# A change to a kernel

A Trainium2 kernel in raw Bass. Each change is traced through the code before it is run; then its result is given, and at the end why.

## The inputs

From the reference program:

~~~python
D_MODEL = 2048
BATCH = 1
SEQ = 512
DEPTH = 1
HEAD_DIM = D_MODEL // 16
A_HEADS = 6
A_KV_HEADS = 2
A_GROUP = A_HEADS // A_KV_HEADS
A_WINDOW = 128
B_HEADS = 6
B_PATTERNS = ((128, 1), (512, 4), (2048, 16))
M_HEADS = 4
MEM_LEN = 256
BLOCK = 128
REL_BUCKETS = 32
REL_MAX_EXACT = 16
REL_MAX_DISTANCE = 2048
D_FF = 5632
CONV_WIDTH = 3
EPS = 1e-6
NEG = -1e30
A_Q = A_HEADS * HEAD_DIM
A_KV = A_KV_HEADS * HEAD_DIM
B_W = B_HEADS * HEAD_DIM
M_W = M_HEADS * HEAD_DIM
MIX_WIDTH = A_Q + B_W + M_W
IN_COLS = A_Q + 2 * A_KV + 3 * B_W + M_W
REL_HEADS = A_HEADS + B_HEADS
kernel_name = "hybrid_swa_sink_dilated_mem_convffn"
_drawn_inputs = setup_inputs
def setup_inputs(seed: int = 0) -> dict:
    key = jax.random.key(seed)
    ks = jax.random.split(key, 20)
    f32 = jnp.float32
    def nrm(k, shape, scale):
        return jax.random.normal(k, shape, f32) * scale
    def gain(k, shape):
        return 1.0 + 0.05 * jax.random.normal(k, shape, f32)
    return {
        "x": nrm(ks[0], (BATCH, SEQ, D_MODEL), 1.0),
        "mem": nrm(ks[1], (BATCH, MEM_LEN, D_MODEL), 1.0),
        "rel_bias": nrm(ks[2], (REL_BUCKETS, REL_HEADS), 0.2),
        "g_mix_pre": gain(ks[3], (DEPTH, D_MODEL)),
        "w_in": nrm(ks[4], (DEPTH, D_MODEL, IN_COLS), D_MODEL ** -0.5),
        "a_sinks": nrm(ks[5], (DEPTH, A_HEADS), 0.5),
        "g_mem": gain(ks[6], (DEPTH, D_MODEL)),
        "w_mem_kv": nrm(ks[7], (DEPTH, D_MODEL, 2 * M_W), D_MODEL ** -0.5),
        "g_out": gain(ks[8], (DEPTH, MIX_WIDTH)),
        "w_out": nrm(ks[9], (DEPTH, MIX_WIDTH, D_MODEL), MIX_WIDTH ** -0.5),
        "g_mix_post": gain(ks[10], (DEPTH, D_MODEL)),
        "g_ffn_pre": gain(ks[11], (DEPTH, D_MODEL)),
        "w_up": nrm(ks[12], (DEPTH, D_MODEL, 2 * D_FF), D_MODEL ** -0.5),
        "conv_w": nrm(ks[13], (DEPTH, CONV_WIDTH, 2 * D_FF), CONV_WIDTH ** -0.5),
        "conv_b": nrm(ks[14], (DEPTH, 2 * D_FF), 0.01),
        "w_down": nrm(ks[15], (DEPTH, D_FF, D_MODEL), D_FF ** -0.5),
        "g_ffn_post": gain(ks[16], (DEPTH, D_MODEL)),
    }
def setup_inputs(seed=0):
    import zlib
    import numpy as np
    out = dict(_drawn_inputs(seed))
    spreads = {}
    factors = {'a_sinks': 8.0, 'conv_b': 6.922}
    for name, (base, spread) in spreads.items():
        noise = np.random.default_rng([zlib.crc32(name.encode()), seed]).standard_normal(out[name].shape)
        drawn = base * np.exp(spread * noise) if base else spread * noise
        out[name] = __import__('jax').numpy.asarray(drawn.astype(out[name].dtype))
    for name, factor in factors.items():
        out[name] = (out[name] * factor).astype(out[name].dtype)
    return out
~~~

## The kernel

This version passes the check below. Parts that the changes do not touch are left out, as marked.

~~~python
import math
from contextlib import ExitStack
import numpy as np
import concourse.bass as bass
from concourse import mybir
F32 = mybir.dt.float32
F32R = mybir.dt.float32r
BF16 = mybir.dt.bfloat16
ACT = mybir.ActivationFunctionType
ALU = mybir.AluOpType
AX = mybir.AxisListType
P = 128
D = 2048
S = 512
# ... lines 15 to 19 left out
A_HEADS, A_KV, B_HEADS, M_HEADS = 6, 2, 6, 4
# ... lines 21 to 32 left out
FT = FF // P
# ... lines 34 to 39 left out
BLK = 512
UNIT = 2048
QTR = UNIT // 4
RLEN = 640
# ... lines 44 to 52 left out
QK = KT // 2
HALF_S = S // 2
CHUNKS = FT // 2
N_PROD = 7
HPS = 2 * N_PROD
H_DOWN = CHUNKS * HPS
# ... lines 59 to 62 left out
FROM_B11, FROM_B21, FROM_T2, FROM_T1, FROM_T3, FROM_B22, FROM_T4 = range(N_PROD)
OP_A11, OP_A12, OP_S2, OP_S1, OP_S3, OP_S4, OP_A22 = range(N_PROD)
LEFT_OF = {P1: OP_A11, P2: OP_A12, P6: OP_S2, P5: OP_S1, P7: OP_S3, P3: OP_S4, P4: OP_A22}
LEFT_COUNT = (2, 4, 5, 6, 7, 8, 9)
# ... lines 67 to 104 left out
NB_MEM, NB_X, NB_A, NB_B, NB_M, NB_Y = 0, 1, 2, 3, 4, 5
# ... lines 106 to 126 left out
def yx_square(what, t, half=0):
    return SQ_YX + YX_SQUARES.index((what, t, half))
def yx_batch(what, t):
    return NB_Y + YX_NORMS.index((what, t))
# ... lines 131 to 189 left out
def build(nc, x, mem, rel_bias, g_mix_pre, w_in, a_sinks, g_mem, w_mem_kv, g_out, w_out,
# ... lines 191 to 202 left out
    with ExitStack() as ctx:
# ... lines 204 to 208 left out
        def sem(name):
            return ctx.enter_context(nc.semaphore(name))
# ... lines 211 to 225 left out
        raw = sb("raw", [P, 2, UNIT])
# ... lines 227 to 272 left out
        raw_q = [raw[:, i, :].rearrange("p (k n) -> p k n", n=2 * P) for i in range(2)]
        hp_raw = raw[:, :, :].rearrange("p s (h n) -> p (s h) n", h=2)
        ring = [ctx.enter_context(nc.psum_tensor(f"ring{i}", [P, BLK], F32)) for i in range(4)]
# ... lines 276 to 278 left out
        copies = nc.dram_tensor("copies", [A_HEADS + B_HEADS, P, RLEN], F32)
        x1_d = nc.dram_tensor("x1_d", [TT, P, D], F32)
        a_d = nc.dram_tensor("a_d", [FT, P, S], F32)
        raw_in = [sem(f"raw_in{i}") for i in range(2)]
        mem_in, x_in = [sem(f"mem_in{i}") for i in range(3)], [sem(f"x_in{t}") for t in range(TT)]
        gain_mem_in = sem("gain_mem_in")
        gain_in, bias_in, conv_in, sinks_in = sem("gain_in"), sem("bias_in"), sem("conv_in"), sem("sinks_in")
        bias_out, copied = sem("bias_out"), sem("copied")
        strip_a_in, strip_b_in = sem("strip_a_in"), sem("strip_b_in")
        x_again, g_in, out_done = sem("x_again"), sem("g_in"), sem("out_done")
        b_in = {n: [sem(f"b{n}_in{i}") for i in range(2)] for n in ("11", "21", "12", "22")}
        x1_out = [sem(f"x1_out{t}") for t in range(TT)]
        a_out = [sem(f"a_out{f}") for f in range(2)]
        stage_in = [sem(f"stage_in{i}") for i in range(7)]
        down_in = [sem(f"down_in{i}") for i in range(8)]
        x1_back, g_f_in = sem("x1_back"), sem("g_f_in")
        hi_done, lo_done, unit_used = sem("hi_done"), sem("lo_done"), sem("unit_used")
        acc_ready, acc_copied, acc_free = sem("acc_ready"), sem("acc_copied"), sem("acc_free")
        ident_ready = sem("ident_ready")
        gains_turned, gains_ready = sem("gains_turned"), sem("gains_ready")
        conv_turned, conv_ready = sem("conv_turned"), sem("conv_ready")
        bias_ready, bias_copied = sem("bias_ready"), sem("bias_copied")
        x_squared, mean0_ready = sem("x_squared"), sem("mean0_ready")
        squared, ms_ready, root_ready, rstd_ready = sem("squared"), sem("ms_ready"), sem("root_ready"), sem("rstd_ready")
        x_scaled, x_scaled_act, o_scaled = sem("x_scaled"), sem("x_scaled_act"), sem("o_scaled")
        h_scaled_act, h_scaled = sem("h_scaled_act"), sem("h_scaled")
        h_turned, h_ready = sem("h_turned"), sem("h_ready")
        sum_ready, left_hi, left_lo = sem("sum_ready"), sem("left_hi"), sem("left_lo")
        turned, turn_hi, turn_free = sem("turned"), sem("turn_hi"), sem("turn_free")
        scores_ready, biased, sink_put = sem("scores_ready"), sem("biased"), sem("sink_put")
        max_ready, exp_done = sem("max_ready"), sem("exp_done")
        probs_turned, probs_copied, rden_ready = sem("probs_turned"), sem("probs_copied"), sem("rden_ready")
# ... lines 311 to 317 stand in the diff
        a_hi_done, a_lo_done = sem("a_hi_done"), sem("a_lo_done")
        down_ready, f_kept, f_summed = sem("down_ready"), sem("f_kept"), sem("f_summed")
        f_squared, f_scaled, out_ready = sem("f_squared"), sem("f_scaled"), sem("out_ready")
        block = ctx.enter_context(nc.Block())
        def turn_bank(n):
            k = n - TURN_O
            if 0 <= k < 4:
                return ring[k]
            return side[1] if 4 <= k < 12 else side[n % 4]
        def wait_complete(eng, n):
            what, value = COMPLETE[n]
            eng.wait_ge(acc_ready if what == "acc" else unit_used, value)
        def gain_row(g):
            return g.rearrange("l (k p) -> (l k) p", p=P)
# ... lines 332 to 354 left out
            if kind == "B":
                return qk[:, 4 * (pr % 2) + 2 + j, b * P:(b + 1) * P]
            return qk[:, 4 * (pr % 2) + 2 + j, b * P:(b + 1) * P]
        def h_t(half, k0, n):
            return x_tok[:, 2 * half:2 * half + 2, k0 * P:(k0 + n) * P].rearrange("p t (k n) -> p k t n", n=P)
        def b11_at(c):
            return quarters[0] if c == 0 else quarters[(1, 3, 0)[c % 3]]
        def b21_at(c):
            return raw_q[1] if c == 0 else quarters[(0, 1, 3)[c % 3]]
        def t1_at(c):
            return quarters[1] if c == 0 else b11_at(c)
        def t2_at(c):
            return quarters[0] if c == 0 else raw_q[1]
        b12_at, b22_at = quarters[2], raw_q[0]
# ... lines 369 to 376 stand in the diff
                  FROM_T3: lambda c: b12_at, FROM_B22: lambda c: b22_at, FROM_T4: t2_at}[p](c)
            return at[:, :, f * P:(f + 1) * P]
        def down_source(d):
            if d < 4:
                return quarters[3 - d // 2][:, :, :].rearrange("p k n -> p (k n)")[:, d % 2 * 1024:d % 2 * 1024 + 1024]
            return hp_raw[:, d % 4, :]
        def down_sem(d):
            return (down_in[d], 16) if d < 4 else (down_in[4 + d % 4], 16 * (d // 4))
        def tile_at(i, lo):
            s = i if i < SLOTS else i - SLOTS
            return lefts[s // 4][lo][:, :, :].rearrange("p (s a) n -> p s (a n)", a=2)[:, s % 4, :]
        def stage_at(i):
            if i < 16:
                return quarters[0][:, :, :].rearrange("p (s a) n -> p s (a n)", a=2)[:, i % 4, :]
# ... lines 391 to 415 left out
        def _(sp):
            def rows(w, first, count, cols):
                return w[first:first + count * P, cols].rearrange("(k p) n -> p k n", p=P)
            def strips(u):
# ... lines 420 to 430 left out
                if 0 <= h < A_HEADS + B_HEADS:
                    if h == 0:
                        sp.wait_ge(copied, 16 * (A_HEADS + B_HEADS))
                    dst, near = (strip_a[:, h, :], 2 * P) if h < A_HEADS else (strip_b[:, h - A_HEADS, :], S)
                    src = bass.AP(tensor=copies, offset=h * P * RLEN + S - near + P - 1,
                                  ap=[[RLEN - 1, P], [1, near]])
                    sp.dma_start(dst, src).then_inc(strip_a_in if h < A_HEADS else strip_b_in, 16)
            def load(u, src, n, part=slice(None)):
                if u >= 2:
                    sp.wait_ge(lo_done, 4 * (u - 1))
                sp.dma_start(raw[:, u % 2, :].rearrange("p (k n) -> p k n", n=n)[:, :, part],
                             src).then_inc(raw_in[u % 2], 16)
# ... lines 443 to 492 left out
            for u in range(U_OUT, U_FFN):
                c, kk = (u - U_OUT) // 4, (u - U_OUT) % 4
                if u == U_OUT + 5:
                    sp.wait_ge(o_stored, N_TASKS)
                    load_b("11", 0, b11_at(0))
                if u == U_OUT + 7:
                    load_b("12", 0, b12_at)
# ... lines 500 to 503 left out
            load_b("21", 0, b21_at(0))
            for t in range(TT):
                sp.wait_ge(x1_ready, 2 * t + 2)
                sp.dma_start(x1_d[t], resid[:, t, :]).then_inc(x1_out[t], 16)
            sp.wait_ge(acc_free, 16)
            load_b("11", 1, b11_at(1))
            def spill(c):
                for f in range(2):
                    sp.wait_ge(prod_done, 2 * c + f + 1)
                    sp.dma_start(a_d[2 * c + f], c_val[:, f, :]).then_inc(a_out[f], 16)
            def load_down(d):
                q, j = d // K_HPS, d % K_HPS
                half, c = q // 4, q % 4
                k0 = half * HALF_TILES + 2 * j
                sp.dma_start(down_source(d).rearrange("p (k n) -> p k n", n=BLK),
                             rows(w_down_d, k0 * P, 2, slice(c * BLK, (c + 1) * BLK))).then_inc(down_sem(d)[0], 16)
# ... lines 520 to 526 stand in the diff
                    sp.wait_ge(c21_done, 2 * CHUNKS)
                else:
                    sp.wait_ge(a_lo_done, i - 2)
                sp.dma_start(stage_at(i), a_d[i]).then_inc(stage_sem(i)[0], 16)
            for c in range(CHUNKS):
                h = HPS * c
                more = c + 1 < CHUNKS
                if more:
                    sp.wait_ge(hp_lo_done, h + 8)
                    load_b("21", c + 1, b21_at(c + 1))
# ... lines 537 to 550 stand in the diff
                if more:
                    sp.wait_ge(hp_lo_done, h + 12)
                    load_b("22", c + 1, b22_at)
                    if c == 0:
                        sp.wait_ge(hp_lo_done, h + 14)
                        load_b("11", c + 2, b11_at(c + 2))
                else:
                    for i in range(4):
                        load_tile(i)
                    sp.wait_ge(hp_lo_done, h + 12)
                    load_down(4)
                    load_down(5)
                    sp.wait_ge(hp_lo_done, h + 14)
                    load_down(6)
# ... lines 565 to 567 left out
            for d in range(N_DOWN):
                if d + 8 < N_DOWN:
                    sp.wait_ge(hp_lo_done, H_DOWN + d + 5)
# ... lines 571 to 577 left out
                if d == 6:
                    spill(CHUNKS - 1)
# ... lines 580 to 582 left out
                if d == 43:
                    sp.wait_ge(hp_used, H_DOWN + 44)
                    sp.wait_ge(tapped, 4 * CHUNKS)
                    for f in range(2):
                        sp.wait_ge(a_out[f], 16 * CHUNKS)
                    for t in range(TT):
                        sp.wait_ge(x1_out[t], 16)
                        sp.dma_start((x1_ab, x1_cd)[t // 2][:, t % 2, :], x1_d[t]).then_inc(x1_back, 16)
                    for half, dst in enumerate((g_f0, g_f1)):
                        sp.dma_start(dst[:, :], g_ffn_post[:, half * D // 2:(half + 1) * D // 2]
                                     .to_broadcast([P, D // 2])).then_inc(g_f_in, 16)
            for t in range(TT):
                for half in range(2):
                    cols = slice(half * D // 2, (half + 1) * D // 2)
                    sp.wait_ge(out_ready, 2 * t + half + 1)
                    sp.dma_start(out_d[:, t, cols], facc[:, t, cols]).then_inc(out_done, 16)
            sp.wait_ge(out_done, 16 * 2 * TT)
        @block.gpsimd
        def _(pool):
            pool.memset(ident[:, :], 0.0).then_inc(ident_ready, 1)
# ... lines 603 to 608 stand in the diff
                if n > 0:
                    act.wait_ge(squared, n)
                act.activation(junk[:, 0:width], src, ACT.Square,
                               accum_out=ssq[:, ssq_col(n):ssq_col(n) + 1]).then_inc(squared, 1)
            def take_root(b, n=TT):
                act.wait_ge(ms_ready, b + 1)
                act.activation(root[:, b, 0:n], mean_sq[:, b, 0:n], ACT.Sqrt).then_inc(root_ready, 1)
            def split_hi(u, r):
                s = u % 2
                if r == 0:
                    act.wait_ge(raw_in[s], raw_count(u))
                    if u >= 2:
                        act.wait_ge(unit_used, u - 1)
                act.activation(w_hi[:, s, r * QTR:(r + 1) * QTR], raw[:, s, r * QTR:(r + 1) * QTR],
                               ACT.Copy).then_inc(hi_done, 1)
            def turn_to_hi(n, dst, gain):
                act.wait_ge(turned, n + 1)
                act.activation(dst, turn_bank(n)[:, 0:dst.shape[-1]], ACT.Copy,
                               scale=gain).then_inc(turn_hi, 1)
            def copy_acc(n):
                wait_complete(act, n)
                src, scale = ring[n % 4], 1.0
                if n < ACC_V:
                    c, t = n // 2, n % 2
                    dst, scale = (mk_tok, mv)[c][:, t, :], rstd[:, NB_MEM, t:t + 1]
                    act.wait_ge(rstd_ready, NB_MEM + 1)
                elif n < ACC_PAIR:
# ... lines 636 to 638 left out
                    dst = v_tok[:, t, c * BLK:(c + 1) * BLK]
                else:
                    i, j = (n - ACC_PAIR) // 2, n % 2
                    dst, scale = pair_place(i, j)
                    if scores_before(i):
                        act.wait_ge(scores_ready, scores_before(i))
                act.activation(dst, src[:, :], ACT.Copy, scale=scale).then_inc(acc_copied, 1)
            def exponentials(n):
# ... lines 647 to 649 left out
                if kind == "M":
                    act.wait_ge(probs_turned, n - 1)
                    src, dst = score_ps[score_bank(n)][:, 0:nk * P], probs[:, n % 2, 0:nk * P]
                else:
                    w = nk * P + (kind == "A")
                    src = dst = probs[:, n % 2, 0:w]
                act.activation(dst, src, ACT.Exp, bias=neg_max[:, n:n + 1],
                               accum_out=den[:, n:n + 1]).then_inc(exp_done, 1)
            def copy_probs(n):
# ... lines 659 to 663 left out
                act.activation(probs_t[:, n % 2, 0:nk * P], turn_ps[:, 0:nk * P],
                               ACT.Copy).then_inc(probs_copied, 1)
# ... lines 666 to 679 left out
            act.activation(gains[:, 0, :], side[3][:, 0:KT], ACT.Copy).then_inc(gains_ready, 1)
# ... lines 681 to 685 left out
            for u in range(U_FFN - 1):
                for r in range(4):
# ... lines 688 to 704 left out
                    if (u, r) in X_SCALE_AT:
                        t = X_SCALE_AT[u, r][1]
                        act.wait_ge(rstd_ready, NB_X + 1)
                        act.activation(x_tok[:, t, :], x_tok[:, t, :], ACT.Copy,
                                       scale=rstd[:, NB_X, t:t + 1]).then_inc(x_scaled_act, 1)
# ... lines 710 to 743 left out
            def scale_h(t, cols=slice(0, D)):
                b = yx_batch("x", t)
                act.wait_ge(rstd_ready, b + 1)
                act.activation(x_tok[:, t, cols], resid[:, t, cols], ACT.Copy,
                               scale=rstd[:, b, 0:1]).then_inc(h_scaled_act, 1)
            def hp_to_hi(h):
                c, p = h // HPS, h % HPS // 2
                if h < 4:
                    act.wait_ge(unit_used, U_FFN - 1 + h // 2)
                else:
                    act.wait_ge(hp_used, h - 3)
                if p == FROM_B11:
                    act.wait_ge(*b_landed("11", c))
                elif p == FROM_B21:
                    act.wait_ge(*b_landed("21", c))
# ... lines 759 to 766 stand in the diff
                act.wait_ge(hp_used, H_DOWN + d - 3)
                act.wait_ge(*down_sem(d))
                act.activation(hp_hi[:, d % 4, :], down_source(d), ACT.Copy).then_inc(hp_hi_done, 1)
            def tile_to_hi(i):
                act.wait_ge(*stage_sem(i))
                act.activation(tile_at(i, 0), stage_at(i), ACT.Copy).then_inc(a_hi_done, 1)
            def h_from_psum(half, k):
                m = 8 * half + k // 2
                act.wait_ge(h_turned, m + 1)
                act.activation(x_tok[:, 2 * half:2 * half + 2, k * P:(k + 1) * P],
# ... lines 777 to 784 stand in the diff
                act.wait_ge(unit_used, U_FFN if op == OP_A12 else U_FFN - 2)
                left_to_hi(lefts[op][0][:, 4 * batch:4 * batch + 4, :].rearrange("p k (t n) -> p k t n", t=2),
                           h_t(0, k0, 4))
            y_square(0)
            take_root(yx_batch("y", 0), 1)
            y_square(1)
            x1_square(0, 0)
            take_root(yx_batch("y", 1), 1)
            x1_square(0, 1)
            take_root(yx_batch("x", 0), 1)
            x1_square(1, 0)
            y_square(2)
            take_root(yx_batch("y", 2), 1)
            x1_square(1, 1)
# ... lines 799 to 821 left out
            def begin_conv(c, val, f):
# ... lines 823 to 833 left out
                act.activation((c_gate, c_val)[val][:, f, :], (u_gate, u_val)[val][:, f, :], ACT.Identity,
                               bias=conv[:, 3, col:col + 1], scale=conv[:, 2, col:col + 1]).then_inc(conv_begun, 1)
# ... lines 836 to 838 left out
            def snap(c, i, f):
                if i < 3:
# ... lines 841 to 843 left out
                    dst = snaps[:, i, f, :]
                else:
                    if c > 0:
                        act.wait_ge(tapped, 4 * (c - 1) + 3 + f)
                    else:
                        act.wait_ge(left_lo, LEFT_COUNT[-1])
                    dst = u_val[:, f, 0:HALF_S]
                act.activation(dst, ring[f][:, 0:HALF_S], ACT.Copy).then_inc(snap_done, 1)
            def sum_to_hi(op):
                if op == OP_S2:
                    act.wait_ge(sum_ready, 2)
                    src = s2_val[:, :, :]
                elif op == OP_S1:
                    act.wait_ge(sum_ready, 1)
                    src = s1_val[:, :, :]
                elif op == OP_S3:
                    act.wait_ge(sum_ready, 3)
                    act.wait_ge(x1_out[0], 16)
                    src = h_t(0, 0, QK)
                elif op == OP_S4:
                    act.wait_ge(sum_ready, 4)
                    src = h_t(0, QK, QK)
                else:
                    act.wait_ge(left_lo, LEFT_COUNT[OP_S4])
                    src = h_t(1, QK, QK)
# ... lines 869 to 875 stand in the diff
                if c < CHUNKS:
                    p, f = s // 2, s % 2
                    if p in (P1, P6, P5, P3):
                        snap(c, (P1, P6, P5, P3).index(p), f)
                    if c == 0 and s == 1:
                        for k in range(QK):
                            h_from_psum(1, k)
                    if c == 0 and s == 2:
                        for k in range(QK, KT):
                            h_from_psum(1, k)
                if w + 4 < H_DOWN:
                    hp_to_hi(w + 4)
                elif w + 4 < H_DOWN + N_DOWN:
                    down_to_hi(w + 4 - H_DOWN)
                if c == 0:
                    if s == 2:
                        sum_to_hi(OP_S2)
                        sum_to_hi(OP_S1)
                    if s == 3:
                        sum_to_hi(OP_S3)
                        sum_to_hi(OP_S4)
                    if s == 4:
                        sum_to_hi(OP_A22)
                if 0 < c <= CHUNKS:
                    if s == 0:
# ... lines 901 to 906 stand in the diff
                    if s == 13:
                        begin_conv(c, 0, 0)
                for i in tiles_at.get(w, []):
                    tile_to_hi(i)
                if kept_at(w) is not None:
                    q, t = kept_at(w)
                    if q < 4:
                        if q == 0 and t == 0:
                            act.wait_ge(a_lo_done, 16)
                            act.wait_ge(hp_lo_done, H_DOWN + 4)
                        act.wait_ge(hp_used, H_DOWN + K_HPS * (q + 1))
                        act.activation(facc[:, t, q * BLK:(q + 1) * BLK], f_bank(q, t)[:, :],
                                       ACT.Copy).then_inc(f_kept, 1)
                    elif q < N_Q - 1:
# ... lines 921 to 927 left out
            for t in range(TT):
                f_square(12 + t, t, 3)
                take_root(NB_F + t, 1)
        @block.vector
        def _(dve):
            def rstd_batch(b, src, n, width):
                dve.tensor_scalar(mean_sq[:, b, 0:n], src, 1.0 / width, EPS, ALU.mult,
                                  ALU.add).then_inc(ms_ready, 1)
                dve.wait_ge(root_ready, b + 1)
                dve.reciprocal(rstd[:, b, 0:n], root[:, b, 0:n]).then_inc(rstd_ready, 1)
                dve.wait_ge(rstd_ready, b + 1)
            def split_lo(u, r):
                s = u % 2
                dve.wait_ge(hi_done, 4 * u + r + 1)
# ... lines 942 to 971 stand in the diff
                                         in1=hi.bitcast(F32), op0=ALU.mult,
                                         op1=ALU.subtract).then_inc(turn_free, 1)
            def softmax_in(n):
                kind, h, b = TASKS[n]
                k0, nk = key_blocks(kind, b)
                w = nk * P
                dve.wait_ge(scores_ready, n + 1)
                src = score_ps[score_bank(n)][:, 0:w]
                if kind != "M":
                    if n >= 2:
                        dve.wait_ge(probs_turned, n - 1)
                    if kind == "A":
                        strip = strip_a[:, h, 2 * P - w:2 * P]
                        dve.tensor_copy(probs[:, n % 2, w:w + 1], sinks[:, h:h + 1]).then_inc(sink_put, 1)
# ... lines 986 to 988 left out
                    dst = probs[:, n % 2, 0:w]
                    dve.tensor_tensor(dst, src, strip, ALU.add).then_inc(biased, 1)
                    dve.wait_ge(biased, n + 1)
                    src = probs[:, n % 2, 0:w + (kind == "A")]
                dve.tensor_reduce(neg_max[:, n:n + 1], src, AX.X, ALU.max,
                                  negate=True).then_inc(max_ready, 1)
            def store(n):
# ... lines 996 to 999 left out
                dve.tensor_scalar(resid[:, b, head * HD:(head + 1) * HD],
                                  value_ps[:, 0:HD], rden[:, n:n + 1], None,
                                  ALU.mult).then_inc(o_stored, 1)
# ... lines 1003 to 1010 left out
            def scale_group(group):
# ... lines 1012 to 1014 left out
                for t in range(TT):
                    o = resid[:, t, head0 * HD:(head0 + heads) * HD]
                    dve.tensor_scalar(o, o, rstd[:, batch, t:t + 1], None, ALU.mult).then_inc(o_scaled, 1)
# ... lines 1018 to 1022 left out
            for u in range(U_FFN - 1):
                for r in range(4):
# ... lines 1025 to 1042 left out
                    if (u, r) == (U_MEM + 4, 3):
                        dve.wait_ge(x_in[TT - 1], 16)
                        dve.tensor_tensor_reduce(out=scrap, in0=x_tok[:, TT - 1, :], in1=x_tok[:, TT - 1, :],
                                                 scale=1.0, scalar=0.0, op0=ALU.mult, op1=ALU.add,
# ... lines 1047 to 1051 left out
                    if (u, r) in X_SCALE_AT:
                        t = X_SCALE_AT[u, r][0]
                        dve.tensor_scalar(x_tok[:, t, :], x_tok[:, t, :], rstd[:, NB_X, t:t + 1], None,
                                          ALU.mult).then_inc(x_scaled, 1)
# ... lines 1056 to 1067 left out
                    if (u, r) == (U_OUT + 9, 2):
                        make_t(0, "T1")
# ... lines 1070 to 1079 left out
                    if u >= U_OUT + 3 and (u - U_OUT) % 4 == 3:
# ... lines 1081 to 1085 left out
                        dve.tensor_tensor(x_tok[:, r, cols], ring[r][:, :], g_row[:, cols],
                                          ALU.mult).then_inc(acc_free, 1)
# ... lines 1088 to 1090 left out
            def y_stats(t):
# ... lines 1092 to 1094 left out
                dve.tensor_reduce(ssq_y[:, t:t + 1], ssq[:, c:c + 13:TT], AX.X, ALU.add).then_inc(y_summed, 1)
                dve.wait_ge(y_summed, t + 1)
                dve.tensor_scalar(mean_sq[:, b, 0:1], ssq_y[:, t:t + 1], 1.0 / D, EPS, ALU.mult,
                                  ALU.add).then_inc(ms_ready, 1)
                cols = slice(3 * BLK, D)
                dve.tensor_tensor(x_tok[:, t, cols], ring[t][:, :], g_row[:, cols],
                                  ALU.mult).then_inc(acc_free, 1)
# ... lines 1102 to 1105 left out
            def x1(t, half):
# ... lines 1107 to 1109 left out
                dve.scalar_tensor_tensor(out=resid[:, t, cols], in0=x_tok[:, t, cols],
                                         scalar=rstd[:, yx_batch("y", t), 0:1], in1=resid[:, t, cols],
                                         op0=ALU.mult, op1=ALU.add).then_inc(x1_ready, 1)
            def x1_stats(t):
                c = ssq_col(yx_square("x", t, 0))
                dve.wait_ge(squared, yx_square("x", t, 0) + 1)
                dve.tensor_scalar(mean0[:, t:t + 1], ssq[:, c:c + 1], 1.0 / D, EPS, ALU.mult,
                                  ALU.add).then_inc(mean0_ready, 1)
                dve.wait_ge(squared, yx_square("x", t, 1) + 1)
                dve.wait_ge(mean0_ready, t + 1)
                dve.scalar_tensor_tensor(out=mean_sq[:, yx_batch("x", t), 0:1], in0=ssq[:, c + 1:c + 2],
                                         scalar=1.0 / D, in1=mean0[:, t:t + 1], op0=ALU.mult,
                                         op1=ALU.add).then_inc(ms_ready, 1)
            def scale_h(t, cols=slice(0, D)):
                dve.wait_ge(x1_ready, 2 * t + 2)
                dve.tensor_scalar(x_tok[:, t, cols], resid[:, t, cols], rstd[:, yx_batch("x", t), 0:1], None,
                                  ALU.mult).then_inc(h_scaled, 1)
            def hp_to_lo(h):
                dve.wait_ge(hp_hi_done, h + 1)
                if h < H_DOWN:
                    view = [w[:, h % 4, :].rearrange("p (k n) -> p k n", n=P) for w in (hp_lo, hp_hi)]
                    src = hp_source(h)
                else:
                    view = [w[:, h % 4, :] for w in (hp_lo, hp_hi)]
                    src = down_source(h - H_DOWN)
                dve.tensor_tensor(view[0], src, view[1].bitcast(F32), ALU.subtract).then_inc(hp_lo_done, 1)
            def tile_to_lo(i):
# ... lines 1137 to 1145 stand in the diff
                left_to_lo(LEFT_COUNT[op] - 1 + batch, lo, h_t(0, k0, 4), hi)
            def by_token_tile(x):
                return x.rearrange("p k (t n) -> p k t n", t=2)
            a11, a12 = h_t(0, 0, QK), h_t(0, QK, QK)
            a21, a22 = h_t(1, 0, QK), h_t(1, QK, QK)
            def add(dst, a, b, op):
                dve.tensor_tensor(dst, a, b, op).then_inc(sum_ready, 1)
            def sum_s1():
                dve.wait_ge(h_ready, 2 * KT)
                dve.wait_ge(unit_used, U_FFN)
                add(by_token_tile(s1_val[:, :, :]), a21, a22, ALU.add)
            def sum_s2():
                dve.wait_ge(sum_ready, 1)
                dve.wait_ge(x1_out[2], 16)
                add(by_token_tile(s2_val[:, :, :]), by_token_tile(s1_val[:, :, :]), a11, ALU.subtract)
            def sum_s3():
                add(a11, a11, a21, ALU.subtract)
            def sum_s4():
                add(a12, a12, by_token_tile(s2_val[:, :, :]), ALU.subtract)
            def sum_to_lo(op):
                src = {OP_S2: s2_val[:, :, :], OP_S1: s1_val[:, :, :], OP_S3: a11, OP_S4: a12, OP_A22: a22}[op]
                hi, lo = [w[:, :, :] for w in lefts[op]]
                if op not in (OP_S2, OP_S1):
                    hi, lo = by_token_tile(hi), by_token_tile(lo)
                if op == OP_S3:
# ... lines 1171 to 1177 stand in the diff
            one_rstd(yx_batch("y", 0))
            x1(0, 0)
            x1(0, 1)
            y_stats(1)
            one_rstd(yx_batch("y", 1))
            x1(1, 0)
            x1_stats(0)
            x1(1, 1)
            one_rstd(yx_batch("x", 0))
            y_stats(2)
            one_rstd(yx_batch("y", 2))
            x1(2, 0)
            x1_stats(1)
            one_rstd(yx_batch("x", 1))
# ... lines 1192 to 1203 left out
            make_t(0, "T2")
# ... lines 1205 to 1214 left out
            def c11(c, f):
                if c == 0 and f == 0:
                    dve.wait_ge(left_lo, LEFT_COUNT[-1])
                dve.tensor_tensor(u_gate[:, f, 0:HALF_S], ring[2 + f][:, 0:HALF_S], snaps[:, 0, f, :],
                                  ALU.add).then_inc(c11_done, 1)
            def c22(c, f):
                dve.wait_ge(snap_done, 8 * c + 4 + f + 1)
                dve.tensor_tensor(u_val[:, f, HALF_S:S], side[f][:, 0:HALF_S], snaps[:, 2, f, :],
                                  ALU.add).then_inc(c22_done, 1)
            def c21(c, f):
                dve.tensor_tensor(u_gate[:, f, HALF_S:S], side[f][:, 0:HALF_S], snaps[:, 1, f, :],
                                  ALU.add).then_inc(c21_done, 1)
            def taps(c, val, f):
# ... lines 1228 to 1230 left out
                dve.scalar_tensor_tensor(out=to[:, 1:S], in0=u[:, 0:S - 1], scalar=conv[:, 1, col:col + 1],
                                         in1=to[:, 1:S], op0=ALU.mult, op1=ALU.add).then_inc(tap_added, 1)
                dve.wait_ge(tap_added, n)
                dve.scalar_tensor_tensor(out=to[:, 2:S], in0=u[:, 0:S - 2], scalar=conv[:, 0, col:col + 1],
                                         in1=to[:, 2:S], op0=ALU.mult, op1=ALU.add).then_inc(tapped, 1)
            def product(c, f):
                dve.wait_ge(gelu_done, 2 * c + f + 1)
                dve.wait_ge(tapped, 4 * c + 3 + f)
                dve.tensor_tensor(c_val[:, f, :], c_val[:, f, :], c_gate[:, f, :], ALU.mult).then_inc(prod_done, 1)
            def sum_f(n, t, c):
                cols = slice(c * BLK, (c + 1) * BLK)
                dve.tensor_tensor(facc[:, t, cols], f_bank(4 + c, t)[:, :], facc[:, t, cols],
                                  ALU.add).then_inc(f_summed, 1)
            def times_gain(n, t, c):
                dve.wait_ge(f_squared, n + 1)
                f = facc[:, t, c * BLK:(c + 1) * BLK]
                dve.tensor_tensor(f, f, (g_f0, g_f1)[c // 2][:, c % 2 * BLK:(c % 2 + 1) * BLK],
                                  ALU.mult).then_inc(f_scaled, 1)
            def after(w):
                c, s = w // HPS, w % HPS
                dve.wait_ge(hp_used, w + 1)
                if w + 4 < H_DOWN + N_DOWN:
                    hp_to_lo(w + 4)
                if c == 0:
                    if s == 1:
                        sum_s1()
                        sum_s2()
                        sum_to_lo(OP_S2)
                        sum_to_lo(OP_S1)
                    if s == 3:
                        sum_s3()
                        sum_to_lo(OP_S3)
                        sum_s4()
                    if s == 4:
                        sum_to_lo(OP_S4)
                    if s == 6:
                        sum_to_lo(OP_A22)
                if 0 < c <= CHUNKS:
                    if s in (1, 2):
                        taps(c - 1, 0, s - 1)
                    if s in (3, 4):
                        taps(c - 1, 1, s - 3)
                    if s == 6:
                        product(c - 1, 0)
                        product(c - 1, 1)
                if c < CHUNKS:
                    if s == 5:
                        make_t(c, "T4")
                    if s == 7:
                        c11(c, 0)
                        c11(c, 1)
                    if s in (8, 9):
# ... lines 1283 to 1291 stand in the diff
                    q, t = kept_at(w)
                    if 4 <= q < N_Q - 1:
                        n = 4 * (q - 4) + t
                        if n == 0:
                            dve.wait_ge(f_kept, 16)
                        dve.wait_ge(hp_used, H_DOWN + K_HPS * (q + 1))
                        sum_f(n, t, q - 4)
                        if n == 1:
                            dve.wait_ge(g_f_in, 32)
                        if n >= 1:
                            times_gain(n - 1, (n - 1) % 4, (n - 1) // 4)
            def finish(t, half):
                cols = slice(half * D // 2, (half + 1) * D // 2)
                f = facc[:, t, cols]
                dve.wait_ge(f_scaled, 12 + t + 1)
                dve.scalar_tensor_tensor(out=f, in0=f, scalar=rstd[:, NB_F + t, 0:1],
                                         in1=(x1_ab, x1_cd)[t // 2][:, t % 2, cols],
                                         op0=ALU.mult, op1=ALU.add).then_inc(out_ready, 1)
# ... lines 1310 to 1313 left out
            for t in range(TT):
# ... lines 1315 to 1317 left out
                dve.tensor_reduce(ssq_y[:, t:t + 1], ssq_f[:, t, :], AX.X, ALU.add).then_inc(y_summed, 1)
                dve.wait_ge(y_summed, TT + t + 1)
                dve.tensor_scalar(mean_sq[:, NB_F + t, 0:1], ssq_y[:, t:t + 1], 1.0 / D, EPS, ALU.mult,
                                  ALU.add).then_inc(ms_ready, 1)
# ... lines 1322 to 1326 left out
        def _(pe):
            def three(dst, a_hi_, a_lo_, b_hi_, b_lo_, first, last):
                pe.matmul(dst, a_hi_, b_hi_, start=first, stop=False)
                pe.matmul(dst, a_hi_, b_lo_, start=False, stop=False)
                return pe.matmul(dst, a_lo_, b_hi_, start=False, stop=last)
# ... lines 1332 to 1350 left out
            def turn(n, srcs):
# ... lines 1352 to 1355 left out
                for i, src in enumerate(srcs):
                    mm = pe.transpose(turn_bank(n)[:, i * P:(i + 1) * P], src, ident[:, :])
# ... lines 1358 to 1557 left out
            def three_more(dst, hi, lo, b_hi, b_lo, first, last):
                pe.matmul(dst, hi, b_hi, start=first, stop=False, skip_group_check=True)
                pe.matmul(dst, hi, b_lo, start=False, stop=False, skip_group_check=True)
                return pe.matmul(dst, lo, b_hi, start=False, stop=last, skip_group_check=True)
            def product(c, p, f):
                h = HPS * c + 2 * p + f
# ... lines 1564 to 1575 left out
                elif p in (P6, P5, P3):
                    pe.wait_ge(snap_done, 8 * c + 2 * (P6, P5, P3).index(p) + f + 1)
# ... lines 1578 to 1584 left out
                pe.wait_ge(hp_lo_done, h + 1)
                if c == 0 and f == 0 and p > P2:
                    pe.wait_ge(left_lo, LEFT_COUNT[LEFT_OF[p]])
                for k in range(QK):
                    if c == 0 and f == 0 and p <= P2 and k % 4 == 0:
                        pe.wait_ge(left_lo, LEFT_COUNT[LEFT_OF[p]] - 1 + k // 4)
# ... lines 1591 to 1594 left out
            for c in range(CHUNKS):
# ... lines 1596 to 1614 left out
            def down_bank_free(q, t):
                if q == 0 and t < 2:
                    pe.wait_ge(snap_done, 8 * (CHUNKS - 1) + 6 + t + 1)
                elif q == 0:
                    pe.wait_ge(c11_done, 2 * (CHUNKS - 1) + t - 1)
                elif q == 1 and t < 2:
                    pe.wait_ge(c21_done, 2 * (CHUNKS - 1) + t + 1)
# ... lines 1622 to 1625 left out
            def down_operands(d):
                pe.wait_ge(hp_lo_done, H_DOWN + d + 1)
# ... lines 1628 to 1660 left out
~~~

## The check

Each version is built for the chip and then run in the instruction-level simulator with its race detector on. The run must end, and the outputs must be finite and agree with the reference within bounds. A version can fail by a data race, a semaphore race, a deadlock, NaN or inf, wrong values, a read of memory that it has not written, or a refusal by the build. The simulator fills memory that was never written with NaN and refuses most reads of bytes that still belong to an earlier tile. The race detector takes semaphore waits and drains, with what follows from them, as order. Queue order serves between TensorE's matmuls and transposes, except in the row-tile case below; on another engine it does not order a compute instruction's write after an earlier compute instruction's read, whatever the distance. It also counts as data races, when nothing orders them, two engines on one PSUM bank and 32-partition quadrant, reads included; two matmuls from different row tiles of one tiling mode into one bank and quadrant; and two Pool instructions in which different Q7 cores both read or both write the same 16 partitions, the cores being counted from each operand's start partition. A wait on an engine's compute instruction covers its earlier compute instructions. Most reads of SBUF or PSUM bytes last written under another tensor's name are refused, padding included.

## Change 1, to the kernel above

~~~diff
--- before.py
+++ after.py
@@ -311,7 +311,7 @@
         values_ready, o_stored = sem("values_ready"), sem("o_stored")
         y_summed, x1_ready = sem("y_summed"), sem("x1_ready")
         hp_hi_done, hp_lo_done, hp_used = sem("hp_hi_done"), sem("hp_lo_done"), sem("hp_used")
-        t_done = sem("t_done")
+        t_done, neg_done, t1_in, t3_in = sem("t_done"), sem("neg_done"), sem("t1_in"), sem("t3_in")
         snap_done, c11_done, c22_done, c21_done = sem("snap_done"), sem("c11_done"), sem("c22_done"), sem("c21_done")
         conv_begun, tap_added, tapped = sem("conv_begun"), sem("tap_added"), sem("tapped")
         gelu_done, prod_done = sem("gelu_done"), sem("prod_done")
@@ -369,8 +369,13 @@
         def b_landed(name, c):
             return b_in[name][c % 2], 16 * (c // 2 + 1)
         def t_count(c, name):
-            order = ("T1", "T3", "T2", "T4") if c == 0 else ("T1", "T2", "T3", "T4")
-            return 4 * c + order.index(name) + 1
+            if c == 0:
+                return ("T1", "T3", "T2", "T4").index(name) + 1
+            return 2 * c + 2 + ("T2", "T4").index(name) + 1
+        def t_ready(c, name):
+            if c > 0 and name in ("T1", "T3"):
+                return (t1_in, t3_in)[name == "T3"], 16 * c
+            return t_done, t_count(c, name)
         def hp_source(h):
             c, p, f = h // HPS, h % HPS // 2, h % 2
             at = {FROM_B11: b11_at, FROM_B21: b21_at, FROM_T2: t2_at, FROM_T1: t1_at,
@@ -520,7 +525,7 @@
             def load_tile(i):
                 sp.wait_ge(a_out[i % 2], 16 * (i // 2 + 1))
                 if i < 4:
-                    sp.wait_ge(t_done, 4 * CHUNKS)
+                    sp.wait_ge(*t_ready(CHUNKS - 1, "T4"))
                 elif i < 16:
                     sp.wait_ge(a_lo_done, i - 3)
                 elif i < 19:
@@ -537,14 +542,14 @@
                     sp.wait_ge(hp_lo_done, h + 10)
                     load_b("12", c + 1, b12_at)
                 else:
-                    sp.wait_ge(t_done, 4 * c)
+                    sp.wait_ge(*t_ready(c - 1, "T4"))
                     load_down(0)
                     load_down(1)
                     sp.wait_ge(hp_lo_done, h + 10)
                     load_down(2)
                     load_down(3)
                 if 0 < c < CHUNKS - 2:
-                    sp.wait_ge(t_done, 4 * c + 4)
+                    sp.wait_ge(*t_ready(c, "T4"))
                     load_b("11", c + 2, b11_at(c + 2))
                 if c > 0:
                     spill(c - 1)
@@ -603,6 +608,15 @@
             pool.wait_ge(ident_ready, 1)
             pool.affine_select(out=ident[:, :], in_=ident[:, :], compare_op=ALU.not_equal, fill=1.0,
                                base=0, pattern=[[-1, P]], channel_multiplier=1).then_inc(ident_ready, 1)
+            for c in range(1, CHUNKS):
+                pool.wait_ge(hp_lo_done, HPS * c + 2)
+                pool.wait_ge(neg_done, c)
+                pool.dma_start(b11_at(c)[:, :, :].rearrange("p k n -> p (k n)"),
+                               b12_at[:, :, :].rearrange("p k n -> p (k n)"), accum_op=ALU.add).then_inc(t1_in, 16)
+                pool.wait_ge(*b_landed("22", c))
+                pool.wait_ge(t1_in, 16 * c)
+                pool.dma_start(b12_at[:, :, :].rearrange("p k n -> p (k n)"),
+                               raw[:, 0, :], accum_op=ALU.add).then_inc(t3_in, 16)
         @block.scalar
         def _(act):
             def square(src, width, n):
@@ -759,8 +773,7 @@
                 elif p == FROM_B22:
                     act.wait_ge(*b_landed("22", c))
                 else:
-                    act.wait_ge(t_done, t_count(c, {FROM_T2: "T2", FROM_T1: "T1", FROM_T3: "T3",
-                                                    FROM_T4: "T4"}[p]))
+                    act.wait_ge(*t_ready(c, {FROM_T2: "T2", FROM_T1: "T1", FROM_T3: "T3", FROM_T4: "T4"}[p]))
                 act.activation(hp_hi[:, h % 4, :].rearrange("p (k n) -> p k n", n=P), hp_source(h),
                                ACT.Copy).then_inc(hp_hi_done, 1)
             def down_to_hi(d):
@@ -777,8 +790,8 @@
                                side[m % 4][:, k % 2 * HALF_S:(k % 2 + 1) * HALF_S]
                                .rearrange("p (t n) -> p t n", t=2),
                                ACT.Copy, scale=gains[:, 3, k:k + 1]).then_inc(h_ready, 1)
-            def left_to_hi(dst, src):
-                act.activation(dst, src, ACT.Copy).then_inc(left_hi, 1)
+            def left_to_hi(dst, src, scale=1.0):
+                act.activation(dst, src, ACT.Copy, scale=scale).then_inc(left_hi, 1)
             def h_to_hi(op, batch):
                 k0 = QK * (op == OP_A12) + 4 * batch
                 act.wait_ge(h_ready, k0 + 4)
@@ -869,7 +882,7 @@
                 dst = lefts[op][0][:, :, :]
                 if op not in (OP_S2, OP_S1):
                     dst = dst.rearrange("p k (t n) -> p k t n", t=2)
-                left_to_hi(dst, src)
+                left_to_hi(dst, src, -1.0 if op == OP_S1 else 1.0)
             def after(w):
                 c, s = w // HPS, w % HPS
                 act.wait_ge(hp_used, w + 1)
@@ -901,6 +914,9 @@
                         begin_conv(c - 1, 0, 1)
                     if s in (2, 3):
                         gelu(c - 1, s - 2)
+                if c + 1 < CHUNKS and s == 9:
+                    act.wait_ge(*b_landed("12", c + 1))
+                    act.activation(b12_at[:, :, :], b12_at[:, :, :], ACT.Copy, scale=-1.0).then_inc(neg_done, 1)
                 if c < CHUNKS:
                     if s in (12, 13):
                         begin_conv(c, 1, s - 12)
@@ -942,30 +958,28 @@
                 q = slice(r * QTR, (r + 1) * QTR)
                 dve.tensor_tensor(w_lo[:, s, q], raw[:, s, q], w_hi[:, s, q].bitcast(F32),
                                   ALU.subtract).then_inc(lo_done, 1)
-            def minus(dst, a, b):
-                dve.tensor_tensor(dst, a, b, ALU.subtract).then_inc(t_done, 1)
+            def combine(dst, a, b, op):
+                dve.tensor_tensor(dst, a, b, op).then_inc(t_done, 1)
             def make_t(c, name):
                 t1, t2 = t1_at(c)[:, :, :], t2_at(c)[:, :, :]
                 b12, b22 = b12_at[:, :, :], b22_at[:, :, :]
                 if name == "T1":
-                    if c > 0:
-                        dve.wait_ge(hp_lo_done, HPS * c + 2)
                     dve.wait_ge(*b_landed("11", c))
                     dve.wait_ge(*b_landed("12", c))
-                    minus(t1, b12, b11_at(c)[:, :, :])
+                    combine(t1, b11_at(c)[:, :, :], b12, ALU.subtract)
                 elif name == "T2":
                     dve.wait_ge(hp_lo_done, HPS * c if c else 2)
                     dve.wait_ge(*b_landed("22", c))
-                    dve.wait_ge(t_done, t_count(c, "T1"))
-                    minus(t2, b22, t1)
+                    dve.wait_ge(*t_ready(c, "T1"))
+                    combine(t2, b22, t1, ALU.add)
                 elif name == "T3":
                     dve.wait_ge(*b_landed("22", c))
-                    dve.wait_ge(t_done, t_count(c, "T1"))
-                    minus(b12, b22, b12)
+                    dve.wait_ge(*t_ready(c, "T1"))
+                    combine(b12, b22, b12, ALU.subtract)
                 else:
                     dve.wait_ge(*b_landed("21", c))
                     dve.wait_ge(hp_lo_done, HPS * c + 6)
-                    minus(t2, b21_at(c)[:, :, :], t2)
+                    combine(t2, b21_at(c)[:, :, :], t2, ALU.subtract)
             def turn_to_lo(n, dst, hi, gain):
                 dve.wait_ge(turn_hi, turn_hi_count(n))
                 dve.scalar_tensor_tensor(out=dst, in0=turn_bank(n)[:, 0:dst.shape[-1]], scalar=gain,
@@ -1137,9 +1151,13 @@
                 dve.wait_ge(a_hi_done, i + 1)
                 dve.tensor_tensor(tile_at(i, 1), stage_at(i), tile_at(i, 0).bitcast(F32),
                                   ALU.subtract).then_inc(a_lo_done, 1)
-            def left_to_lo(n, dst, src, hi):
+            def left_to_lo(n, dst, src, hi, negated=False):
                 dve.wait_ge(left_hi, n)
-                dve.tensor_tensor(dst, src, hi.bitcast(F32), ALU.subtract).then_inc(left_lo, 1)
+                if negated:
+                    dve.scalar_tensor_tensor(out=dst, in0=src, scalar=-1.0, in1=hi.bitcast(F32), op0=ALU.mult,
+                                             op1=ALU.subtract).then_inc(left_lo, 1)
+                else:
+                    dve.tensor_tensor(dst, src, hi.bitcast(F32), ALU.subtract).then_inc(left_lo, 1)
             def h_to_lo(op, batch):
                 k0 = QK * (op == OP_A12) + 4 * batch
                 hi, lo = [w[:, 4 * batch:4 * batch + 4, :].rearrange("p k (t n) -> p k t n", t=2) for w in lefts[op]]
@@ -1171,7 +1189,7 @@
                     dve.wait_ge(x1_out[1], 16)
                 if op == OP_S4:
                     dve.wait_ge(x1_out[3], 16)
-                left_to_lo(LEFT_COUNT[op], lo, src, hi)
+                left_to_lo(LEFT_COUNT[op], lo, src, hi, op == OP_S1)
             make_t(0, "T3")
             dve.wait_ge(x_again, 16)
             y_stats(0)
@@ -1283,9 +1301,8 @@
                         c22(c, s - 8)
                     if s in (12, 13):
                         c21(c, s - 12)
-                    if c + 1 < CHUNKS:
-                        if s in (11, 12, 13):
-                            make_t(c + 1, ("T1", "T2", "T3")[s - 11])
+                    if c > 0 and s == 0:
+                        make_t(c, "T2")
                 for i in tiles_at.get(w, []):
                     tile_to_lo(i)
                 if kept_at(w) is not None:
~~~

### Trace

1. The diff, hunk by hunk.
   - Semaphores: `neg_done`, `t1_in`, `t3_in` are added.
   - `t_count`: for c > 0 only T2 and T4 count on `t_done`. `t_ready` sends T1/T3 of c > 0 to `t1_in`/`t3_in` at 16c.
   - `load_tile` and the chunk loop on SP: `t_done` waits reworded through `t_ready`.
   - Pool: per chunk c ≥ 1, two accumulating DMAs, `b12_at` into `b11_at(c)` and `raw[:, 0, :]` into `b12_at`.
   - `hp_to_hi`: the wait goes through `t_ready`.
   - `left_to_hi`: a scale argument, -1 for OP_S1.
   - ACT `after`: at s == 9, negate `b12_at` in place and increment `neg_done`.
   - `minus` becomes `combine`; T1 becomes B11 - B12, T2 becomes B22 + T1.
   - `left_to_lo`: a negated form for OP_S1.
   - DVE `after`: the calls at s = 11, 12, 13 that made T1, T2, T3 of c+1 go; T2 of c is made at s == 0 for c > 0.

2. Counts of `t_done`. Chunk 0 makes T1, T3, T2, T4 on DVE: 1, 2, 3, 4. For c = 1, `2 * c + 2 + ... + 1` gives T2 = 5, T4 = 6; c = 2 gives 7 and 8. The last chunk's T4 is 2·CHUNKS + 2, which is 4 plus two for each later chunk. All increments come from DVE. The numbers agree with the calls.

3. Algebra. Old T1 = B12 - B11 and T2 = B22 - T1 = B22 + B11 - B12. New T1 = B11 - B12 and T2 = B22 + T1, the same T2. For c > 0 the DMA adds -B12 into B11, giving new T1; then B22 into -B12, giving B22 - B12, the old T3. T4 stays B21 - T2. The S1·T1 product changes sign in T1, and S1 changes sign in both parts: `scale=-1.0` for hi, and `src * -1 - hi` for lo. The values close.

4. Does the negation on ACT meet the wrong bytes, or block for ever? In chunk 0 it stands in `after(9)`. It waits `b_landed("12", 1)`. SP loads that after `hp_lo_done` 10, that is, after h = 8 and 9 (FROM_T3) have read `b12_at`. ACT's `after(9)` has already waited `hp_used` 10, which needs those lo parts. Nothing that this load needs depends on ACT passing the wait, so this one closes.

5. Are the Pool DMAs ordered for c = 1? `pool.wait_ge(hp_lo_done, HPS * c + 2)` is 16, so h = 14 and 15, the two readers of B11 in `quarters[3]`, are finished; each lo waited for its hi. `neg_done` 1 covers the source. The T3 DMA waits `b_landed("22", 1)` and then `t1_in` 16, so the read of `b12_at` by the first DMA is over before its overwrite. The Trainium skill's DMA page says one DMA is not ordered after another by queue, only by the full completion count, and an accumulating DMA must come from GpSimd; both hold here. One increment of `t1_in` is in flight at a time. The next chunk's T3 increment follows `hp_lo_done` 30, which already includes the readers that waited `t3_in` 16. No semaphore race is seen.

6. Is h = 14..17 reachable for chunk 1 after the removal of the s = 11, 12, 13 calls? Those indices are FROM_B11 (p = 0) and FROM_B21 (p = 1). They wait only on `b_landed`. They are made in `after(10)` to `after(13)` on ACT and DVE, so `hp_hi_done` and `hp_lo_done` reach 18.

7. Now `after(14)`, c = 1, s = 0. ACT calls `hp_to_hi(w + 4)` with h = 18: `h % HPS // 2` = 4 // 2 = 2 = FROM_T2. The branch is `act.wait_ge(*t_ready(c, ...))`, which is `t_done` ≥ 5. Who supplies the fifth increment? Only `make_t(1, "T2")`.

8. Where does DVE make it? In its own `after(14)`: first `dve.wait_ge(hp_used, w + 1)`, then `hp_to_lo(w + 4)`, which begins `dve.wait_ge(hp_hi_done, h + 1)`, that is 19. Only further down stands `if c > 0 and s == 0: make_t(c, "T2")`. So DVE waits for the nineteenth `hp_hi_done`, which ACT gives after `t_done` 5, which DVE gives after passing that same wait.

9. Could another instruction break the circle? `hp_hi_done` rises in h order on ACT: `hp_to_hi(18)` is the only source of the nineteenth, since `hp_to_hi(19)` stands in ACT's `after(15)`. On DVE, T4 of chunk 1 comes at s == 5, later in the same stream. Chunk 0 leaves `t_done` at 4. Could a left-out line call `make_t(1, "T2")` earlier? Unchanged lines served the old version, where T2 of c+1 came from the removed `make_t(c + 1, ("T1", "T2", "T3")[s - 11])` and the counts summed to four per chunk; an extra call would have broken those counts. None is available.

10. Why did the old placement work? At s = 12 of chunk 0, w = 12, DVE ran `hp_to_lo(16)` (FROM_B21) and then made T2, two trips before `hp_to_lo(18)`. The look-ahead of 4 makes s == 0 already the trip that consumes T2. Compare T4: made at s == 5, first used at h = 14c + 12, which is `hp_to_lo` at s == 8; that keeps three trips of slack.

11. Does any other engine unblock it? Pool's first DMA needs `hp_lo_done` 16, already met, and completes; `t1_in` reaches 16, but T2 is never issued. PE can use at most the hp parts up to h = 17 and then waits `hp_lo_done` 19. SP waits for `hp_lo_done` 22 for the next `21` load. All stop.

12. Could something fail before w = 14? Chunk 0's path keeps DVE for T1 to T4 with the same waits, and the early accumulate into `quarters[3]` and `b12_at` closed in step 5. No earlier fault is found. The circle in steps 7 and 8 is on program order alone, so it occurs on every schedule: DVE waits for ACT's `hp_hi_done` 19, ACT for DVE's `t_done` 5. The forecast is a hang at the first trip of chunk 1.

Verdict before the run: it deadlocks (chance of passing: 2 in 100).

### Result

The version deadlocked.

~~~text
DeadlockException: Deadlock detected!
simulate(): machine quiescent with 43 timeline(s) still parked — deadlock:
  core 0 I-12257: parked on SemWait { wait: SyncWait { sync_type: semaphore, id: 197, ant_name: Some("hp_lo_done"), wait_mode: sem_ge_imm, wait_value: Some(19), wait_reg: None }, receive_overhead_ns: 29 }
  core 0 I-12
~~~

## Trying a fix

Steps 7 and 8 found it. The visible `hp_lo_done` 19 is the part that `hp_to_lo(18)` must make; it waits for `hp_hi_done` 19, held behind `t_done` 5, issued only later by `make_t(1, "T2")`. The rest of the message is cut.

~~~diff
--- before.py
+++ after.py
@@ -1302,6 +1302,6 @@
                     if s in (12, 13):
                         c21(c, s - 12)
-                    if c > 0 and s == 0:
-                        make_t(c, "T2")
+                    if c + 1 < CHUNKS and s == 13:
+                        make_t(c + 1, "T2")
                 for i in tiles_at.get(w, []):
                     tile_to_lo(i)
~~~

T2 is now made one trip before its first consumer. At s == 13 its requirements are reachable: `hp_to_lo` at s == 11 releases the Pool's T1 DMA, the negation stands at s == 9, and SP loads `22` after part 12. Counts stay two per later chunk, and `hp_lo_done` guards `raw_q[1]`. The remaining risk is a fault hidden behind the hang, in the accumulating DMAs or a left-out bank wait. Chance of passing: 82 in 100.

The patched version passed the check.

The run confirms that making T2 at s == 13 of the preceding chunk removes the circle, and that no second fault stood behind it in the checker; the patched version was not run on a chip. The patch cures the fault and keeps the Pool DMAs and the negation. DVE now waits for `t1_in` at s == 13. A call directly before `hp_to_lo(w + 4)` at s == 0 would also stand ahead of the wait for `hp_hi_done` 19.

## Why change 1 failed

The rule comes from the code: each engine runs its own stream in order, and a `wait_ge` blocks everything behind it. A producer must therefore stand before any wait in its own stream that depends on its result. Before the change the calls at s = 11, 12 and 13 of the preceding chunk kept T1, T2 and T3 ahead of the look-ahead that reads them.

A chip would hang too (not run): the waits are semaphores in the code, and the Trainium skill's page on debugging hangs lists unsatisfiable semaphore waits as a cause.

The trace in hindsight. The forecast was right, and steps 7 and 8 decided it.

One false step, harmless. Step 6 says h = 14..17 "wait only on `b_landed`". `hp_to_hi` also runs `act.wait_ge(hp_used, h - 3)`, here 11 to 14, and `after(10)` to `after(13)` have already waited for those same values.

The patched version keeps the Pool DMAs and the negation, so the doubts closed in steps 4 and 5 are settled for the checker.

Step 9's denial of an extra `make_t` call argues from counts, since some DVE lines are left out; the deadlock bears it out.

To carry over. When a producer call is moved to a later trip of a look-ahead loop, find the first trip whose look-ahead consumes its result, and check that the call stands before the in-order wait on that consumer in the producer's own stream.
